# A change to a kernel

A Trainium2 kernel in raw Bass. Each change is traced through the code before it is run; then its result is given, and at the end why.

## The inputs

From the reference program:

~~~python
D_MODEL = 1024
BATCH = 1
SEQ = 1024
DEPTH = 1
HEAD_DIM = 64
N_SB_HEADS = 8
N_FOX_HEADS = 8
D_SB = N_SB_HEADS * HEAD_DIM
D_FOX = N_FOX_HEADS * HEAD_DIM
D_MIX = D_SB + D_FOX
D_IN = 3 * D_SB + 3 * D_FOX + D_MIX + N_FOX_HEADS
Q_BLOCK = 128
EPS = 1e-6
kernel_name = "hybrid_stickbreaking_fox_adaln"
_drawn_inputs = setup_inputs
def setup_inputs(seed: int = 0) -> dict:
    key = jax.random.key(seed)
    ks = jax.random.split(key, 12)
    x = jax.random.normal(ks[0], (BATCH, SEQ, D_MODEL), jnp.float32)
    c = jax.random.normal(ks[1], (BATCH, D_MODEL), jnp.float32)
    w_ada = jax.random.normal(ks[2], (DEPTH, D_MODEL, 3 * D_MODEL), jnp.float32) * (0.1 * D_MODEL ** -0.5)
    b_ada = jax.random.normal(ks[3], (DEPTH, 3 * D_MODEL), jnp.float32) * 0.02
    g_norm = 1.0 + 0.02 * jax.random.normal(ks[4], (DEPTH, D_MODEL), jnp.float32)
    w_in = jax.random.normal(ks[5], (DEPTH, D_MODEL, D_IN), jnp.float32) * (D_MODEL ** -0.5)
    b_f = (jnp.linspace(1.0, 6.0, N_FOX_HEADS, dtype=jnp.float32)[None, :]
           + 0.1 * jax.random.normal(ks[6], (DEPTH, N_FOX_HEADS), jnp.float32))
    g_grp = 1.0 + 0.02 * jax.random.normal(ks[7], (DEPTH, D_MIX), jnp.float32)
    w_out = jax.random.normal(ks[8], (DEPTH, D_MIX, D_MODEL), jnp.float32) * (D_MIX ** -0.5)
    g_final = 1.0 + 0.02 * jax.random.normal(ks[9], (D_MODEL,), jnp.float32)
    return {"x": x, "c": c, "w_ada": w_ada, "b_ada": b_ada, "g_norm": g_norm,
            "w_in": w_in, "b_f": b_f, "g_grp": g_grp, "w_out": w_out, "g_final": g_final}
def setup_inputs(seed=0):
    import zlib
    import numpy as np
    out = dict(_drawn_inputs(seed))
    spreads = {}
    factors = {'g_norm': 3.303, 'g_grp': 5.587, 'g_final': 2.848}
    for name, (base, spread) in spreads.items():
        noise = np.random.default_rng([zlib.crc32(name.encode()), seed]).standard_normal(out[name].shape)
        drawn = base * np.exp(spread * noise) if base else spread * noise
        out[name] = __import__('jax').numpy.asarray(drawn.astype(out[name].dtype))
    for name, factor in factors.items():
        out[name] = (out[name] * factor).astype(out[name].dtype)
    return out
~~~

## The kernel

This version passes the check below. Parts that the changes do not touch are left out, as marked.

~~~python
from contextlib import ExitStack
# ... lines 2 to 8 stand in the diff
    ALU = mybir.AluOpType
    ACT = mybir.ActivationFunctionType
    P = 128
    SEQ, D = x.shape
    HD = 64
    DC = D // P
    TB = SEQ // P
    HALF = 512
    NHALF = SEQ // HALF
# ... lines 18 to 38 left out
    blocks = [(0, "q"), (0, "k"), (0, "v"), (-1, "f")]
    for p in range(PAIRS):
        if p + 1 < PAIRS:
            blocks += [(p + 1, "q"), (p + 1, "k"), (p, "g"), (p + 1, "v")]
        else:
# ... lines 44 to 51 stand in the diff
    k_units = [i for i, u in enumerate(units) if u[1] == "k"]
    def w_block(p, kind):
        t, j = p % 2, p // 2
        group = 6 + t if kind == "g" else 3 * t + "qkv".index(kind)
        return w_blocks[group * (N_TYPE // P) + j]
    first_pieces = [(0, 0), (0, 1), (0, 2)]
# ... lines 58 to 66 stand in the diff
    FX_PIECE = numbered([(g, j) for g in all_units if not is_sb(g) for j in range(len(pieces(g)))])
    SB_UNIT = numbered([g for g in all_units if is_sb(g)])
# ... lines 69 to 107 left out
    x_tiles = x.rearrange("(t p) d -> t p d", p=P)
    out_tiles = out.rearrange("(t p) d -> t p d", p=P)
    ada_tiles = w_ada_t.rearrange("(n p) k -> n p k", p=P)
    wo_tiles = w_out.rearrange("(m p) n -> m p n", p=P)
    ctx = ExitStack()
    with ctx:
        def sb(name, shape, dt=fp32):
            return ctx.enter_context(nc.sbuf_tensor(name, shape, dt))
        def sem(name):
            return ctx.enter_context(nc.semaphore(name))
# ... lines 118 to 122 left out
        gate_dram = nc.dram_tensor("gate_scratch", (1, D), fp32, kind="Internal").ap()
        h_hi = sb("h_hi", [P, DC, SEQ], fp32r)
        h_lo = sb("h_lo", [P, DC, SEQ], fp32r)
# ... lines 126 to 129 left out
        def sb_with_early(name, shape, early_shapes):
            base = (nc.sbuf_base + 31) // 32 * 32
            whole = sb(name, shape, fp32r)
            size = 4
            for n in shape[1:]:
                size *= n
            assert nc.sbuf_base == base + size
            early, at = [], base
            for i, early_shape in enumerate(early_shapes):
                early.append(nc.alloc_sbuf_tensor_at(f"{name}_early{i}", early_shape, fp32, offset=at))
                at += 4 * int(np.prod(early_shape[1:]))
# ... lines 141 to 149 stand in the diff
        CUM = [work[:, 4, :], work[:, 5, :]]
        VT = work[:, 6, :]
        O_T = work[:, 7, :]
        G_T = work[:, 8, :]
        spare = sb("spare", [P, 2, HALF])
        gate_half = spare[:, 0, :]
        o_shift = spare[:, 1, :].rearrange("p (s n) -> p s n", s=2)
        ident = sb("ident", [P, P])
# ... lines 158 to 164 stand in the diff
        g_norm_sb = small[:, 48:56]
        g_grp_sb = small[:, 56:64]
        a_cols = small[:, 176:184]
        root_first = small[:, 184:185]
        ss_x = small[:, 72:80]
        rms_v = small[:, 80:96]
        rms_s = small[:, 96:112]
        rms_y = small[:, 112:128]
# ... lines 173 to 181 left out
        psum = ctx.enter_context(nc.psum_tensor("psum", [P, 8, 512], fp32))
        PROJ = [psum[:, i, :] for i in range(8)]
        SCORE = [psum[:, 2, :], psum[:, 3, :], psum[:, 4, :]]
        TRANS = [psum[:, 5, :], psum[:, 6, :]]
# ... lines 186 to 206 stand in the diff
        s_ones = sem("s_ones")
        s_wraw = sem("s_wraw")
        s_wearly = [sem(f"s_wearly{i}") for i in range(3)]
        s_fzero = sem("s_fzero")
        s_whi = sem("s_whi")
        s_wlo = sem("s_wlo")
        s_proj = sem("s_proj")
# ... lines 214 to 254 left out
        s_id = sem("s_id")
        s_gate = sem("s_gate")
        s_gst = sem("s_gst")
# ... lines 258 to 266 left out
        s_xr = [sem(f"s_xr{i}") for i in range(TB)]
# ... lines 268 to 278 stand in the diff
            if b in (2, 3):
                flat = stacks[:, 1, :, :, :].rearrange("p h s (c n) -> p (h s) c n", n=P)
                return flat[:, 2 * (b - 2)], flat[:, 2 * (b - 2) + 1]
            return w_hi[:, b % 2], w_lo[:, b % 2]
        def ada_column_of(n):
            return n // 2 + DC * (n % 2) if n < 2 * DC else n
# ... lines 285 to 297 left out
        Z = [G_T, R[0], R[1], VT, CUM[0], G_T, R[0], R[1]]
        RES = Z[STORED:] + [U[1], O_T, U[0]]
        SQUARES = U[0]
# ... lines 301 to 309 stand in the diff
            return max((m for m in range(n) if ada_slot(m) == ada_slot(n)), default=None)
        @block.sync
        def _(sp):
            sp.dma_start(CUM[0], c[0:1, :].partition_broadcast(P)).then_inc(s_c, 16)
            def load_w(b):
                sp.wait_ge(s_wlo, 1 if b == N_FIRST else b)
                sp.dma_start(w_raw[:], w_block(*blocks[b])).then_inc(s_wraw, 16)
            def load_ada(n):
                if n == 6:
                    sp.wait_ge(s_cact, 1)
# ... lines 320 to 339 stand in the diff
                slot = n % 2
                if (n - 1) // DC != n // DC and kind == "w":
                    sp.wait_ge(s_gst, 16)
                    if n > 0:
                        sp.wait_ge(s_jlo, n)
                    sp.dma_start(gate_half, gate_dram[0:1, cols].partition_broadcast(P)).then_inc(s_grow, 16)
# ... lines 346 to 392 left out
            for g in range(UNITS):
                p, i = g // STEPS, g % STEPS
# ... lines 395 to 400 stand in the diff
                    load_job(JOB_AT[p, i])
# ... lines 402 to 447 left out
        def _(pool):
# ... lines 449 to 455 left out
            def split_w(b):
                if b >= N_FIRST:
                    before = b - N_FIRST if b < N_FIRST + 2 else b - 2
                    pool.wait_ge(s_proj, unit_no[blocks[before] + (1,)] + 1)
                hi, lo = w_parts(b)
                if b >= N_FIRST:
                    pool.wait_ge(s_wraw, 16 * (b - N_FIRST + 2))
                    nc.gpsimd.tensor_scalar(hi, w_raw[:], 1.0, 1.0, ALU.mult, ALU.mult).then_inc(s_whi, 1)
                pool.wait_ge(s_whi, b + 1)
                if blocks[b][1] == "f":
                    nc.gpsimd.tensor_tensor(hi[:, :, F_LO:F_LO + 8], raw_of(b), hi[:, :, 0:8].bitcast(fp32),
                                            ALU.subtract).then_inc(s_wlo, 1)
                    return
                nc.gpsimd.tensor_tensor(lo, raw_of(b), hi.bitcast(fp32), ALU.subtract).then_inc(s_wlo, 1)
# ... lines 470 to 488 left out
            def load_y_parts(m):
# ... lines 490 to 497 left out
                elif m < 4:
                    hi, lo = y_parts(m)
                    pool.dma_start(lo, y_split_dram[m, :, 0, :]).then_inc(s_ypl[m], 16)
                    pool.dma_start(hi, y_split_dram[m, :, 1, :]).then_inc(s_ypl[m], 16)
                else:
                    pool.dma_start(stacks[:, 1, 0, 0:2, :], y_split_dram[m]).then_inc(s_ypl[m], 16)
            def load_wo(kind, half):
                rows = slice(kind * DC // 2, (kind + 1) * DC // 2)
# ... lines 506 to 526 stand in the diff
                nc.gpsimd.tensor_tensor(U[g % 2][:, 0:n - 1], U[g % 2][:, 0:n - 1], R[g % 2][:, 1:n],
                                        ALU.mult).then_inc(s_prob, 1)
# ... lines 529 to 590 left out
        def _(act):
            act.dma_start(ident[:], identity).then_inc(s_id, 16)
            act.dma_start(w_raw[:], w_block(0, "q")).then_inc(s_wraw, 16)
            act.dma_start(small[:, 24:65], const_cols).then_inc(s_const, 16)
            act.dma_start(w_early[:, 0], w_block(0, "k")).then_inc(s_wearly[0], 16)
            act.dma_start(w_early[:, 1], w_block(0, "v")).then_inc(s_wearly[1], 16)
            act.dma_start(w_f_raw[:], w_f).then_inc(s_wearly[2], 16)
# ... lines 598 to 630 stand in the diff
                st = p % 2
                cols = slice(th * HALF, (th + 1) * HALF)
                if first:
                    act.wait_ge(s_proj, u + 1)
                if kind == "k":
                    for a in range(2):
                        src = bank[a * HD:(a + 1) * HD, :]
                        if a == 0 and first or a == 1 and second:
                            nc.scalar.activation(stacks[0:HD, st, a, 1, cols], src, ACT.Copy)
                            nc.scalar.activation(stacks[HD:P, st, a, 1, cols], src,
                                                 ACT.Copy).then_inc(s_phi if a else s_phk, 1)
                    return
                if not first:
                    return
                if kind == "q":
                    nc.scalar.activation(stacks[0:HD, st, 0, 0, cols], bank[0:HD, :], ACT.Copy, scale=SCALE)
# ... lines 647 to 654 stand in the diff
                elif kind == "g":
                    if p == LAST:
                        act.wait_ge(s_wlo, len(blocks))
                    elif p >= 1:
                        act.wait_ge(s_yst, 16 * p)
                    else:
# ... lines 661 to 667 stand in the diff
                    if is_sb(g):
# ... lines 669 to 674 left out
                        bank = SCORE[(S_PIECE[g, j] - 1) % 3][:, 0:e - a]
                        nc.scalar.activation(U[g % 2][:, a:e], bank, ACT.Sigmoid)
                        nc.scalar.activation(R[g % 2][:, a:e], bank, ACT.Sigmoid, scale=-1.0).then_inc(s_sig, 1)
                if not is_sb(g):
                    n = (g % TB + 1) * P
                    act.wait_ge(s_max, FX_UNIT[g])
                    nc.scalar.activation(U[g % 2][:, 0:n], U[g % 2][:, 0:n], ACT.Exp, bias=neg_max[:, g % 2:g % 2 + 1],
                                         accum_out=row_sum[:, g % 2:g % 2 + 1]).then_inc(s_exp, 1)
            def values_out(q):
# ... lines 684 to 687 left out
                nc.scalar.activation(o_shift[a * HD:(a + 1) * HD, q % 2, :], OUT[HD:P, 0:2 * P],
                                     ACT.Copy).then_inc(s_pvs, 1)
# ... lines 690 to 695 stand in the diff
                                                bank[:, :, a * HD:(a + 1) * HD], ACT.Copy)
                last.then_inc(s_thi, 1)
            def pt_out(g):
                for j, (a, e) in enumerate(tgroups(g)):
# ... lines 700 to 703 left out
                    bank = TRANS[(n - 1) % 2][:, 0:(e - a) * P].rearrange("p (b q) -> p b q", q=P)
# ... lines 705 to 709 left out
            def last_squares():
                assert D == 2 ** (2 * (D.bit_length() // 2))
                t = TB - 1
                for half, done, sums in ((0, s_finh, ss_x[:, t:t + 1]), (1, s_fin, ss_last)):
                    act.wait_ge(done, 1 if half == 0 else TB)
                    place = (t % 2) * D + half * HALF
                    nc.scalar.activation(pt_hi[:].rearrange("p a n -> p (a n)")[:, place:place + HALF],
                                         RES[t][:, half * HALF:(half + 1) * HALF], ACT.Square, scale=D ** -0.5,
                                         accum_out=sums).then_inc(s_fsq, 1)
                act.wait_ge(s_rv, 5 + t)
                nc.scalar.activation(row_sum[:, t % 2:t % 2 + 1], row_max[:, t % 2:t % 2 + 1],
                                     ACT.Sqrt).then_inc(s_rs, 1)
            def final_square(t):
                act.wait_ge(s_fin, t + 1)
                nc.scalar.activation(pt_hi[:].rearrange("p a n -> p (a n)")[:, (t % 2) * D:(t % 2 + 1) * D], RES[t],
                                     ACT.Square, accum_out=ss_x[:, t:t + 1]).then_inc(s_fsq, 1)
# ... lines 726 to 744 stand in the diff
                nc.scalar.activation(CUM[1][0:8, :], G_T[0:8, :], ACT.Abs, bias=b_f_sb).then_inc(s_fa, 1)
                act.wait_ge(s_fa, 1)
                nc.scalar.activation(CUM[1][0:8, :], CUM[1][0:8, :], ACT.Exp, scale=-1.0).then_inc(s_fa, 1)
                act.wait_ge(s_fa, 2)
# ... lines 749 to 755 stand in the diff
                p, i = g // STEPS, g % STEPS
                u = 2 * N_FIRST + 8 * p + i // 2
                if p == LAST and i == squares_step(p) + 1:
                    act.wait_ge(s_rv, 3)
                    nc.scalar.activation(rms_s[:, 0:TB], rms_v[:, 0:TB], ACT.Sqrt).then_inc(s_rs, 1)
# ... lines 761 to 792 left out
        def _(dve):
            refined = [0]
            def inverse_root(y, v, s, t, number):
# ... lines 796 to 803 left out
                nc.vector.tensor_scalar(t, t, -0.5, 1.5, ALU.mult, ALU.add).then_inc(s_rn, 1)
                dve.wait_ge(s_rn, steps + 4)
                nc.vector.tensor_tensor(y, y, t, ALU.mult).then_inc(s_rn, 1)
                dve.wait_ge(s_rn, steps + 5)
                refined[0] += 5
# ... lines 809 to 847 stand in the diff
                dve.wait_ge(s_ada, 2 * d + 2)
                nc.vector.tensor_tensor(ada[:, d:d + 1], ada[:, d:d + 1], b_ada_sb[:, d:d + 1], ALU.add)
# ... lines 850 to 870 stand in the diff
                st = p % 2
                cols = slice(th * HALF, (th + 1) * HALF)
                if kind == "v":
                    return
                if kind == "k":
                    for a in range(2):
                        if a == 0 and first or a == 1 and second:
                            if a == 0:
                                dve.wait_ge(s_phk, k_units.index(u) + 1)
                            else:
                                dve.wait_ge(s_phi, u + 1)
                            for half in range(2):
                                last = nc.vector.tensor_tensor(
                                    stacks[half * HD:(half + 1) * HD, st, a, 2, cols], bank[a * HD:(a + 1) * HD, :],
                                    stacks[0:HD, st, a, 1, cols].bitcast(fp32), ALU.subtract)
                            if a == 1:
                                last.then_inc(s_plo, 1)
                    return
                if not first:
                    return
                dve.wait_ge(s_phi, u + 1)
                if kind == "q":
                    for a in range(2):
                        last = nc.vector.scalar_tensor_tensor(
                            out=stacks[HD:P, st, a, 0, cols], in0=bank[a * HD:(a + 1) * HD, :], scalar=SCALE,
                            in1=stacks[0:HD, st, a, 0, cols].bitcast(fp32), op0=ALU.mult, op1=ALU.subtract)
                    last.then_inc(s_plo, 1)
                elif kind == "g":
                    gate = gate_of(p)[:, cols]
                    nc.vector.scalar_tensor_tensor(out=gate, in0=bank, scalar=g_grp_sb[:, p_col(p):p_col(p) + 1],
                                                   in1=gate, op0=ALU.mult, op1=ALU.mult).then_inc(s_plo, 1)
                else:
                    nc.vector.tensor_tensor(G_T[0:8, cols], bank[0:8, :], CUM[1][0:8, cols],
                                            ALU.add).then_inc(s_plo, 1)
# ... lines 905 to 975 left out
            def forget_sums():
# ... lines 977 to 984 left out
                nc.vector.tensor_tensor_scan(CUM[0][0:8, :], G_T[0:8, :], CUM[1][0:8, :], 0.0, ALU.add,
                                             ALU.add).then_inc(s_f, 1)
            def split_y(m, source):
                hi, lo = y_parts(m)
                n = Y_SPLIT[m]
# ... lines 990 to 1026 stand in the diff
                if g + 1 < UNITS and not is_sb(g + 1):
                    inverse_sum(g + 1)
                u = 2 * N_FIRST + 8 * p + i // 2
# ... lines 1030 to 1033 left out
                    vt_out(p + 1, 0)
                if i == V_STEPS[1]:
# ... lines 1036 to 1041 stand in the diff
                        dve.wait_ge(s_tfree, T_ITEM["SS", LAST - 1, 0])
                        mean_square(rms_v[:, 0:TB], ss_o[:, 0:TB], N_TYPE)
                if p == LAST and i == squares_step(p) + 1:
                    inverse_root(rms_y[:, 0:TB], rms_v[:, 0:TB], rms_s[:, 0:TB], rms_t[:, 0:TB], 3)
# ... lines 1046 to 1108 left out
                if t >= 1:
                    final_norm(t - 1)
# ... lines 1111 to 1127 stand in the diff
                bank = PROJ[proj_bank(u)]
                cols = slice(th * HALF, (th + 1) * HALF)
                if first == 0:
                    pe.wait_ge(s_wlo, b + 1)
                    earlier = [v for v in range(u) if proj_bank(v) == proj_bank(u)]
                    if earlier:
                        before = units[earlier[-1]]
                        if before[1] == "v":
                            pe.wait_ge(s_phi, earlier[-1] + 1)
# ... lines 1137 to 1150 stand in the diff
            def scores(g):
                p, a, qb = unit(g)
# ... lines 1153 to 1190 left out
            def transpose_probs(g):
                pe.wait_ge(s_prob, g + 1)
                for j, (a, e) in enumerate(tgroups(g)):
                    bank = next_bank(("T", g, j))
                    for k in range(a, e):
                        last = nc.tensor.transpose(bank[:, (k - a) * P:(k - a + 1) * P],
                                                   U[g % 2][:, k * P:(k + 1) * P], ident[:])
                    last.then_inc(s_t, 1)
            def sum_squares(p):
                pe.wait_ge(s_sq, p + 1)
# ... lines 1201 to 1207 stand in the diff
                g = 2 * q + 1
# ... lines 1209 to 1213 left out
                for k in range(qb + 2):
                    c0 = 0 if k <= qb else P
                    for n, src in enumerate((pt_hi, pt_lo)):
                        last = nc.tensor.matmul(OUT[:, c0:2 * P], v_stack[:, p % 2, a, k, :], src[:, k, c0:2 * P],
# ... lines 1218 to 1243 left out
            def fx_part(t, pairs):
# ... lines 1245 to 1256 left out
                for half in range(2):
                    last = out_products(2 * (t % 4) + half, 1, t, half, pairs)
                    if t == TB - 1 and half == 0:
# ... lines 1260 to 1277 stand in the diff
                u = 2 * N_FIRST + 8 * p + i // 2
                if u < len(units) and (p + 1 < PAIRS or i < 4):
                    proj(u, (i % 2) * DC // 2, (i % 2 + 1) * DC // 2)
# ... lines 1281 to 1304 left out
def kernel(x, c, w_ada, b_ada, g_norm, w_in, b_f, g_grp, w_out, g_final):
    import concourse.bacc as bacc
    from concourse.bass_utils import run_bass_kernel_spmd
    def columns(v):
# ... lines 1309 to 1314 stand in the diff
        w_in[:, :128 * n_blocks].reshape(d // 128, 128, n_blocks, 128).transpose(2, 1, 0, 3))
    w_f = np.ascontiguousarray(w_in[:, 128 * n_blocks:].reshape(d // 128, 128, -1).transpose(1, 0, 2))
    b_f_rows = np.zeros((128, 1), np.float32)
    b_f_rows[:8, 0] = np.asarray(b_f).reshape(-1)
# ... lines 1319 to 1324 stand in the diff
        "in_w_blocks": w_blocks,
        "in_w_f": w_f,
        "in_w_out": np.ascontiguousarray(np.asarray(w_out)[0]),
# ... lines 1328 to 1337 left out
~~~

## The check

Each version is built for the chip and then run in the instruction-level simulator with its race detector on. The run must end, and the outputs must be finite and agree with the reference within bounds. A version can fail by a data race, a semaphore race, a deadlock, NaN or inf, wrong values, a read of memory that it has not written, or a refusal by the build. The simulator fills memory that was never written with NaN and refuses most reads of bytes that still belong to an earlier tile. The race detector takes semaphore waits and drains, with what follows from them, as order. Queue order serves between TensorE's matmuls and transposes, except in the row-tile case below; on another engine it does not order a compute instruction's write after an earlier compute instruction's read, whatever the distance. It also counts as data races, when nothing orders them, two engines on one PSUM bank and 32-partition quadrant, reads included; two matmuls from different row tiles of one tiling mode into one bank and quadrant; and two Pool instructions in which different Q7 cores both read or both write the same 16 partitions, the cores being counted from each operand's start partition. A wait on an engine's compute instruction covers its earlier compute instructions. Most reads of SBUF or PSUM bytes last written under another tensor's name are refused, padding included.

## Change 1, to the kernel above

~~~diff
--- before.py
+++ after.py
@@ -2,7 +2,7 @@
 import numpy as np
 import concourse.bass as bass
 from concourse import mybir
-def hybrid_trunk_kernel(nc, x, c, w_ada_t, const_cols, w_blocks, w_f, w_out, g_final, identity, out):
+def hybrid_trunk_kernel(nc, x, x_t, c, w_ada_t, const_cols, w_blocks, w_f, w_out, g_final, identity, out):
     fp32 = mybir.dt.float32
     fp32r = mybir.dt.float32r
     bf16 = mybir.dt.bfloat16
@@ -44,8 +44,7 @@
             blocks += [(p, "g")]
     N_FIRST = 4
     F_LO = 32
-    units = [(p, kind, h) for h in range(NHALF) for p, kind in blocks[:N_FIRST - 1]]
-    units += [(-1, "f", h) for h in range(NHALF)]
+    units = [(p, kind, h) for h in range(NHALF) for p, kind in blocks[:N_FIRST]]
     units += [(p, kind, h) for p, kind in blocks[N_FIRST:] for h in range(NHALF)]
     block_no = {b: i for i, b in enumerate(blocks)}
     unit_no = {u: i for i, u in enumerate(units)}
@@ -58,9 +57,6 @@
     for d in range(3, DC):
         first_pieces += [(1, d - 3), (0, d)]
     first_pieces += [(1, d) for d in range(DC - 3, DC)]
-    PIECE_NO = {e: i for i, e in enumerate(first_pieces)}
-    def before_piece(n, th):
-        return sum(t == th for t, _ in first_pieces[:n])
     all_units = list(range(UNITS))
     S_PIECE = numbered([(g, j) for g in all_units for j in range(len(pieces(g)))])
     SB_PIECE = numbered([(g, j) for g in all_units if is_sb(g) for j in range(len(pieces(g)))])
@@ -141,9 +137,9 @@
             assert at <= nc.sbuf_base
             return whole, early
         stacks, (w_early, ada_early) = sb_with_early("stacks", [P, 2, 2, 3, SEQ], [[P, 2, DC, P], [P, 3, SEQ]])
-        v_stack, (x_late,) = sb_with_early("v_stack", [P, 2, 2, TB, P], [[P, 4, SEQ]])
-        pt_hi = sb("pt_hi", [P, TB, 2 * P], fp32r)
-        pt_lo = sb("pt_lo", [P, TB, 2 * P], fp32r)
+        v_stack, (x_late,) = sb_with_early("v_stack", [P, 2, 2, TB, P], [[P, DC, HALF]])
+        pt_hi, (x_sq, root_diag) = sb_with_early("pt_hi", [P, TB, 2 * P], [[P, 2, HALF], [P, 2, HALF]])
+        pt_lo, (roots,) = sb_with_early("pt_lo", [P, TB, 2 * P], [[P, 2, HALF]])
         work = sb("work", [P, 9, SEQ])
         U = [work[:, 0, :], work[:, 1, :]]
         R = [work[:, 2, :], work[:, 3, :]]
@@ -158,7 +154,8 @@
         ident_bf = sb("ident_bf", [P, P], bf16)
         mask_f = sb("mask_f", [P, 2, P])
         mask_bf = sb("mask_bf", [P, 2, P], bf16)
-        ones = sb("ones", [P, 1])
+        ones_square = sb("ones", [P, P])
+        ones = ones_square[:, 0:1]
         small = sb("small", [P, 192])
         ada = small[:, 0:24]
         b_ada_sb = small[:, 24:48]
@@ -186,21 +183,23 @@
         OUT = psum[:, 7, :]
         s_const = sem("s_const")
         s_x = [sem(f"s_x{i}") for i in range(TB)]
-        s_wa = [sem(f"s_wa{i}") for i in range(7)]
+        s_xsq = sem("s_xsq")
+        s_xsum = sem("s_xsum")
+        s_diag = sem("s_diag")
+        s_rdown = sem("s_rdown")
+        s_rall = sem("s_rall")
+        s_xscaled = sem("s_xscaled")
+        s_wa = [sem(f"s_wa{i}") for i in range(9)]
         s_c = sem("s_c")
         s_csig = sem("s_csig")
         s_cact = sem("s_cact")
         s_ada = sem("s_ada")
         s_b1 = sem("s_b1")
         s_acol = sem("s_acol")
-        s_ssx = sem("s_ssx")
         s_rv = sem("s_rv")
         s_rs = sem("s_rs")
         s_rn = sem("s_rn")
-        s_xn = [sem(f"s_xn{i}") for i in range(2)]
-        s_xt = sem("s_xt")
         s_hhi = sem("s_hhi")
-        s_hf = [sem(f"s_hf{i}") for i in range(2)]
         s_hlo = sem("s_hlo")
         s_mask = sem("s_mask")
         s_maskb = sem("s_maskb")
@@ -268,11 +267,13 @@
         s_store = [sem(f"s_store{i}") for i in range(TB)]
         block = ctx.enter_context(nc.Block())
         def proj_bank(u):
-            return (2, 3, 4, 0, 1, 7, 5, 6)[u] if u < 2 * N_FIRST else u % 2
-        def x_piece_bank(n):
-            return 5 + n % 2
-        def x_tile(t):
-            return work[:, t, :] if t < 4 else x_late[:, t - 4, :]
+            return (2, 3, 4, 5, 0, 1, 7, 6)[u] if u < 2 * N_FIRST else u % 2
+        SUM_BANK = (0, 7)
+        ROOT_BANK = (1, 6)
+        def x_tile(th, d):
+            return x_late[:, d, :] if th else work[:, d // 2, (d % 2) * HALF:(d % 2 + 1) * HALF]
+        def x_room(th, d):
+            return x_late[:, d:d + 2, :] if th else work[:, d // 2, :].rearrange("p (a n) -> p a n", a=2)
         def raw_of(b):
             return (w_raw[:], w_early[:, 0], w_early[:, 1], w_f_raw[:])[b] if b < N_FIRST else w_raw[:]
         def w_parts(b):
@@ -301,9 +302,15 @@
         def gate_of(p):
             return GATE_LAST if p == LAST else G_T
         ADA_SLOTS = [VT, O_T, G_T, ada_early[:, 0, :], ada_early[:, 1, :], ada_early[:, 2, :], CUM[1]]
-        GATE_SLOTS = [1, 2, 6]
+        LATE_SLOTS = 2
+        GATE_FROM = 1
         def ada_slot(n):
-            return n % 7 if n < 2 * DC else GATE_SLOTS[(n - 2 * DC) % 3]
+            return n % 7 if n < 2 * DC else 7 + n % LATE_SLOTS
+        def ada_stage(n):
+            if n < 2 * DC:
+                return ADA_SLOTS[ada_slot(n)]
+            slot = n % LATE_SLOTS
+            return x_late[:, DC - 4 + 2 * slot:DC - 2 + 2 * slot, :].rearrange("p a n -> p (a n)")
         def ada_loads(n):
             return sum(ada_slot(m) == ada_slot(n) for m in range(n + 1))
         def ada_slot_before(n):
@@ -320,20 +327,27 @@
                 before = ada_slot_before(n)
                 if before is not None:
                     sp.wait_ge(s_ada, before + 1)
-                sp.dma_start(ADA_SLOTS[ada_slot(n)], ada_tiles[ada_column_of(n)]).then_inc(s_wa[ada_slot(n)], 16)
-            for t in range(4):
-                sp.dma_start(x_tile(t), x_tiles[t]).then_inc(s_x[t], 16)
-            for n in range(6):
+                if n >= 2 * DC:
+                    sp.wait_ge(s_xscaled, 2 * DC)
+                sp.dma_start(ada_stage(n), ada_tiles[ada_column_of(n)]).then_inc(s_wa[ada_slot(n)], 16)
+            def load_x(th, j):
+                sp.dma_start(x_room(th, 2 * j),
+                             x_t[th, 2 * j:2 * j + 2].rearrange("c p n -> p c n")).then_inc(s_x[4 * th + j], 16)
+            for j in range(4):
+                load_x(0, j)
+            for n in range(4):
                 load_ada(n)
-            for t in range(4, TB):
-                sp.dma_start(x_tile(t), x_tiles[t]).then_inc(s_x[t], 16)
-            for n in range(6, 3 * DC):
+            for j in range(4):
+                load_x(1, j)
+            for n in range(4, 2 * DC):
                 load_ada(n)
-                if n == 2 * DC - 1:
-                    load_w(N_FIRST)
-            sp.wait_ge(s_gate, 1)
-            sp.dma_start(gate_dram.rearrange("a (b p) -> p (a b)", p=P), a_cols,
-                         allow_slow_non_contiguous=True).then_inc(s_gst, 16)
+            load_w(N_FIRST)
+            for n in range(2 * DC, 2 * DC + LATE_SLOTS):
+                load_ada(n)
+            def store_gate():
+                sp.wait_ge(s_gate, 1)
+                sp.dma_start(gate_dram.rearrange("a (b p) -> p (a b)", p=P), a_cols,
+                             allow_slow_non_contiguous=True).then_inc(s_gst, 16)
             def load_job(n):
                 kind, half, m = jobs[n]
                 cols = slice(half * HALF, (half + 1) * HALF)
@@ -395,6 +409,10 @@
                 b = N_FIRST + 4 * p + i // 4 + 1
                 if i % 4 == 0 and b < len(blocks):
                     load_w(b)
+                if p == 0 and GATE_FROM <= i < GATE_FROM + DC - LATE_SLOTS:
+                    load_ada(2 * DC + LATE_SLOTS + i - GATE_FROM)
+                if p == 0 and i == GATE_FROM + DC:
+                    store_gate()
                 if (p, i) in JOB_AT:
                     if len(pending) == 2:
                         store_job(pending.pop(0))
@@ -506,21 +524,8 @@
                 cols = slice(half * HALF, (half + 1) * HALF)
                 pool.dma_start(h_lo[:, rows, cols], w_split_dram[half, 0, :, rows, :]).then_inc(s_wol[2 * kind + half], 16)
                 pool.dma_start(h_hi[:, rows, cols], w_split_dram[half, 1, :, rows, :]).then_inc(s_wol[2 * kind + half], 16)
-            def h_lo_piece(n):
-                th, d = first_pieces[n]
-                pool.wait_ge(s_hf[th], before_piece(n, th) + 1)
-                cols = slice(th * HALF, (th + 1) * HALF)
-                nc.gpsimd.tensor_tensor(h_lo[:, d, cols], spare[:, n % 2, :], h_hi[:, d, cols].bitcast(fp32),
-                                        ALU.subtract).then_inc(s_hlo, 1)
-            split_w(0)
-            split_w(1)
-            pool.wait_ge(s_rn, 5)
-            nc.gpsimd.tensor_scalar(x_tile(3), x_tile(3), rms_y[:, 3:4], 1.0, ALU.mult, ALU.mult).then_inc(s_xn[0], 1)
-            split_w(2)
-            for n in range(2 * DC):
-                h_lo_piece(n)
-                if n == 2:
-                    split_w(3)
+            for b in range(N_FIRST):
+                split_w(b)
             def sb_probs(g):
                 n = (g % TB + 1) * P
                 pool.wait_ge(s_scan, SB_UNIT[g])
@@ -598,33 +603,36 @@
             act.wait_ge(s_c, 16)
             nc.scalar.activation(CUM[1], CUM[0], ACT.Sigmoid).then_inc(s_csig, 1)
             act.wait_ge(s_ones, 1)
-            nc.scalar.activation(root_first, ones[:], ACT.Sqrt)
-            def x_squares(t):
-                act.wait_ge(s_x[t], 16)
-                if t >= 2:
-                    act.wait_ge(s_ssx, t - 1)
-                nc.scalar.activation(pt_hi[:, 4 * (t % 2):4 * (t % 2) + 4, :],
-                                     x_tile(t).rearrange("p (a n) -> p a n", a=4), ACT.Square,
-                                     accum_out=ss_x[:, t:t + 1]).then_inc(s_ssx, 1)
+            nc.scalar.activation(root_first, ones, ACT.Sqrt)
+            def x_squares(th):
+                for d in range(DC):
+                    n = th * DC + d
+                    if d % 2 == 0:
+                        act.wait_ge(s_x[n // 2], 16)
+                    if n >= 2:
+                        act.wait_ge(s_xsum, n - 1)
+                    nc.scalar.activation(x_sq[:, n % 2, :], x_tile(th, d), ACT.Square).then_inc(s_xsq, 1)
             def x_roots(h):
                 act.wait_ge(s_rv, h + 1)
                 nc.scalar.activation(rms_s[:, 4 * h:4 * h + 4], rms_v[:, 4 * h:4 * h + 4], ACT.Sqrt).then_inc(s_rs, 1)
+            def roots_down(h):
+                act.wait_ge(s_rdown, h + 1)
+                nc.scalar.activation(roots[:, h, :], psum[:, ROOT_BANK[h], :], ACT.Copy).then_inc(s_rall, 1)
+            def split_first_w(b):
+                hi = w_parts(b)[0]
+                if b == 0:
+                    act.wait_ge(s_wraw, 16)
+                else:
+                    act.wait_ge(s_wearly[b - 1], 16)
+                if blocks[b][1] == "f":
+                    act.wait_ge(s_fzero, 1)
+                    hi = hi[:, :, 0:8]
+                nc.scalar.activation(hi, raw_of(b), ACT.Copy).then_inc(s_whi, 1)
             def h_piece(n):
                 th, d = first_pieces[n]
-                act.wait_ge(s_xt, n + 1)
-                act.wait_ge(s_acol, d + 1)
-                nc.scalar.activation(h_hi[:, d, th * HALF:(th + 1) * HALF], psum[:, x_piece_bank(n), :],
-                                     ACT.Identity, scale=a_cols[:, d:d + 1],
+                act.wait_ge(s_xscaled, n + 1)
+                nc.scalar.activation(h_hi[:, d, th * HALF:(th + 1) * HALF], spare[:, n % 2, :], ACT.Identity,
                                      bias=ada[:, d:d + 1]).then_inc(s_hhi, 1)
-                if th == 0:
-                    if n >= 2:
-                        act.wait_ge(s_hlo, n - 1)
-                    nc.scalar.activation(spare[:, n % 2, :], psum[:, x_piece_bank(n), :], ACT.Identity,
-                                         scale=a_cols[:, d:d + 1], bias=ada[:, d:d + 1]).then_inc(s_hf[0], 1)
-            def normalise_x(h, tiles):
-                act.wait_ge(s_rn, 5 * (h + 1))
-                for t in tiles:
-                    nc.scalar.activation(x_tile(t), x_tile(t), ACT.Copy, scale=rms_y[:, t:t + 1]).then_inc(s_xn[h], 1)
             def proj_out(u, first=True, second=True):
                 p, kind, th = units[u]
                 bank = PROJ[proj_bank(u)]
@@ -647,8 +655,6 @@
                     nc.scalar.activation(stacks[0:HD, st, 1, 0, cols], bank[HD:P, :], ACT.Copy,
                                          scale=SCALE).then_inc(s_phi, 1)
                 elif kind == "v":
-                    if p == 0:
-                        act.wait_ge(s_ada, 2 * DC)
                     if p >= 2:
                         act.wait_ge(s_tfree, T_ITEM["SS", p - 2, 0])
                     nc.scalar.activation(VT[:, cols], bank, ACT.Copy).then_inc(s_phi, 1)
@@ -661,7 +667,6 @@
                         act.wait_ge(s_f, 4)
                     nc.scalar.activation(gate_of(p)[:, cols], bank, ACT.Sigmoid).then_inc(s_phi, 1)
                 else:
-                    act.wait_ge(s_ada, 3 * DC)
                     nc.scalar.activation(CUM[1][0:8, cols], bank[F_LO:F_LO + 8, :], ACT.Copy).then_inc(s_phi, 1)
             def scores_out(g):
                 for j, (a, e) in enumerate(pieces(g)):
@@ -690,6 +695,8 @@
             def vt_out(p, j):
                 n = T_ITEM["V", p, j]
                 act.wait_ge(s_t, n)
+                if (p, j) == (1, 0):
+                    act.wait_ge(s_ada, 3 * DC)
                 bank = TRANS[(n - 1) % 2].rearrange("p (b d) -> p b d", d=P)
                 for a in range(2):
                     last = nc.scalar.activation(v_stack[:, p % 2, a, 4 * j:4 * j + 4, 0:HD],
@@ -726,19 +733,21 @@
                 act.wait_ge(s_rv, 5 + t)
                 nc.scalar.activation(row_sum[:, t % 2:t % 2 + 1], row_max[:, t % 2:t % 2 + 1],
                                      ACT.Sqrt).then_inc(s_rs, 1)
-            for t in range(4):
-                x_squares(t)
+            split_first_w(0)
+            x_squares(0)
+            split_first_w(1)
             x_roots(0)
-            normalise_x(0, [2])
+            split_first_w(2)
+            roots_down(0)
+            split_first_w(3)
             for n in range(2 * DC):
-                if n in (1, 2):
-                    x_squares(2 * n + 2)
-                    x_squares(2 * n + 3)
-                if n == 3:
+                if first_pieces[n] == (0, 2):
+                    x_squares(1)
                     x_roots(1)
-                    normalise_x(1, [6, 7])
+                if first_pieces[n] == (1, 0):
+                    roots_down(1)
                 h_piece(n)
-            for u in range(4):
+            for u in range(N_FIRST):
                 proj_out(u)
             def forget_sums():
                 act.wait_ge(s_plo, LO_UNITS[-1, "f", 1])
@@ -749,7 +758,7 @@
                 nc.scalar.activation(CUM[1][0:8, :], CUM[1][0:8, :], ACT.Ln, bias=1.0).then_inc(s_fa, 1)
             scores_out(0)
             scores_out(1)
-            for u in range(4, 2 * N_FIRST):
+            for u in range(N_FIRST, 2 * N_FIRST):
                 proj_out(u)
             vt_out(0, 0)
             for g in range(UNITS):
@@ -809,39 +818,29 @@
             def mean_square(v, ss, n):
                 nc.vector.tensor_scalar(v, ss, 1.0 / n, EPS, ALU.mult, ALU.add).then_inc(s_rv, 1)
             def x_roots(h):
-                dve.wait_ge(s_ssx, 4 * h + 4)
-                mean_square(rms_v[:, 4 * h:4 * h + 4], ss_x[:, 4 * h:4 * h + 4], D)
+                dve.wait_ge(s_xsum, DC * (h + 1))
+                mean_square(rms_v[:, 4 * h:4 * h + 4], psum[:, SUM_BANK[h], 0:4], D)
                 dve.wait_ge(s_rv, h + 1)
                 inverse_root(rms_y[:, 4 * h:4 * h + 4], rms_v[:, 4 * h:4 * h + 4], rms_s[:, 4 * h:4 * h + 4],
                              rms_t[:, 4 * h:4 * h + 4], h + 1)
-            def normalise_x(h, tiles):
-                for t in tiles:
-                    nc.vector.tensor_scalar(x_tile(t), x_tile(t), rms_y[:, t:t + 1], None,
-                                            ALU.mult).then_inc(s_xn[h], 1)
-            def split_first_w(b):
-                hi = w_parts(b)[0]
-                if b == 0:
-                    dve.wait_ge(s_wraw, 16)
-                else:
-                    dve.wait_ge(s_wearly[b - 1], 16)
-                if blocks[b][1] == "f":
-                    dve.wait_ge(s_fzero, 1)
-                    hi = hi[:, :, 0:8]
-                nc.vector.tensor_copy(hi, raw_of(b)).then_inc(s_whi, 1)
-            nc.vector.memset(ones[:], 1.0).then_inc(s_ones, 1)
+                for t in range(4):
+                    last = nc.vector.tensor_scalar(root_diag[:, h, t * P:(t + 1) * P], ident[:],
+                                                   rms_y[:, 4 * h + t:4 * h + t + 1], None, ALU.mult)
+                last.then_inc(s_diag, 1)
+            nc.vector.memset(ones_square[:], 1.0).then_inc(s_ones, 1)
             nc.vector.memset(ss_o, 0.0).then_inc(s_ones, 1)
+            dve.wait_ge(s_id, 16)
+            nc.vector.tensor_copy(ident_bf[:], ident[:]).then_inc(s_maskb, 1)
+            dve.wait_ge(s_mask, 3)
+            nc.vector.tensor_copy(mask_bf[:], mask_f[:]).then_inc(s_maskb, 1)
             dve.wait_ge(s_csig, 1)
             nc.vector.tensor_tensor(CUM[0], CUM[0], CUM[1], ALU.mult).then_inc(s_cact, 1)
             dve.wait_ge(s_cact, 1)
             def ada_column(n):
-                stage = ADA_SLOTS[ada_slot(n)]
+                stage = ada_stage(n)
                 dve.wait_ge(s_wa[ada_slot(n)], 16 * ada_loads(n))
-                if n >= 2:
-                    dve.wait_ge(s_ada, n - 1)
                 col = ada_column_of(n)
-                nc.vector.tensor_tensor_reduce(out=pt_lo[:, 4 * (n % 2):4 * (n % 2) + 4, :],
-                                               in0=stage.rearrange("p (a n) -> p a n", a=4),
-                                               in1=CUM[0].rearrange("p (a n) -> p a n", a=4), scale=1.0, scalar=0.0,
+                nc.vector.tensor_tensor_reduce(out=stage, in0=stage, in1=CUM[0], scale=1.0, scalar=0.0,
                                                op0=ALU.mult, op1=ALU.add,
                                                accum_out=ada[:, col:col + 1]).then_inc(s_ada, 1)
             def norm_columns(d):
@@ -850,21 +849,25 @@
                 nc.vector.scalar_tensor_tensor(out=a_cols[:, d:d + 1], in0=ada[:, DC + d:DC + d + 1],
                                                scalar=b_ada_sb[:, DC + d:DC + d + 1], in1=g_norm_sb[:, d:d + 1],
                                                op0=ALU.add, op1=ALU.mult).then_inc(s_acol, 1)
-            for b in range(N_FIRST):
-                split_first_w(b)
             dve.wait_ge(s_const, 16)
             nc.vector.tensor_scalar(b_ada_sb[:, DC:2 * DC], b_ada_sb[:, DC:2 * DC], 1.0, None,
                                     ALU.add).then_inc(s_b1, 1)
-            x_roots(0)
-            normalise_x(0, range(2))
             dve.wait_ge(s_b1, 1)
-            def h_piece(n):
+            def scale_x(n):
+                th, d = first_pieces[n]
+                dve.wait_ge(s_rall, th + 1)
+                dve.wait_ge(s_acol, d + 1)
+                if n >= 2:
+                    dve.wait_ge(s_hlo, n - 1)
+                nc.vector.scalar_tensor_tensor(out=spare[:, n % 2, :], in0=x_tile(th, d), scalar=a_cols[:, d:d + 1],
+                                               in1=roots[:, th, :], op0=ALU.mult, op1=ALU.mult).then_inc(s_xscaled, 1)
+            def h_lo_piece(n):
                 th, d = first_pieces[n]
                 dve.wait_ge(s_hhi, n + 1)
-                if n >= 2:
-                    dve.wait_ge(s_hlo, n - 1)
-                nc.vector.tensor_scalar(spare[:, n % 2, :], psum[:, x_piece_bank(n), :],
-                                        a_cols[:, d:d + 1], ada[:, d:d + 1], ALU.mult, ALU.add).then_inc(s_hf[1], 1)
+                cols = slice(th * HALF, (th + 1) * HALF)
+                nc.vector.scalar_tensor_tensor(out=h_lo[:, d, cols], in0=spare[:, n % 2, :], scalar=ada[:, d:d + 1],
+                                               in1=h_hi[:, d, cols].bitcast(fp32), op0=ALU.add,
+                                               op1=ALU.subtract).then_inc(s_hlo, 1)
             def proj_out(u, first=True, second=True):
                 p, kind, th = units[u]
                 bank = PROJ[proj_bank(u)]
@@ -990,37 +993,31 @@
                 nc.vector.tensor_copy(hi, source).then_inc(s_yhi, 1)
                 dve.wait_ge(s_yhi, n)
                 nc.vector.tensor_tensor(lo, source, hi.bitcast(fp32), ALU.subtract).then_inc(s_ylo, 1)
-            for n, (th, d) in enumerate(first_pieces):
-                if th == 0:
-                    ada_column(2 * d)
-                    ada_column(2 * d + 1)
-                    norm_columns(d)
-                    continue
-                if d == 0:
+            def columns(d):
+                ada_column(2 * d)
+                ada_column(2 * d + 1)
+                norm_columns(d)
+            x_roots(0)
+            columns(0)
+            scale_x(0)
+            columns(1)
+            h_lo_piece(0)
+            scale_x(1)
+            columns(2)
+            h_lo_piece(1)
+            for n in range(2, 2 * DC):
+                if first_pieces[n] == (1, 0):
                     x_roots(1)
-                    normalise_x(1, [4, 5])
-                h_piece(n)
-            for n in range(2 * DC, 2 * DC + 4):
-                ada_column(n)
-            proj_out(0)
-            proj_out(1)
-            dve.wait_ge(s_id, 16)
-            nc.vector.tensor_copy(ident_bf[:], ident[:]).then_inc(s_maskb, 1)
-            dve.wait_ge(s_mask, 3)
-            nc.vector.tensor_copy(mask_bf[:], mask_f[:]).then_inc(s_maskb, 1)
-            proj_out(3)
+                scale_x(n)
+                if first_pieces[n][0] == 0 and first_pieces[n][1] + 1 < DC:
+                    columns(first_pieces[n][1] + 1)
+                h_lo_piece(n)
+            for u in (0, 1, 3):
+                proj_out(u)
             scores_out(0)
             scores_out(1)
-            for n in range(2 * DC + 4, 3 * DC):
-                ada_column(n)
-            proj_out(4)
-            proj_out(6)
-            proj_out(7)
-            dve.wait_ge(s_ada, 3 * DC)
-            dve.wait_ge(s_hlo, 2 * DC)
-            nc.vector.scalar_tensor_tensor(out=a_cols[:], in0=ada[:, 2 * DC:3 * DC], scalar=1.0,
-                                           in1=b_ada_sb[:, 2 * DC:3 * DC], op0=ALU.add,
-                                           op1=ALU.add).then_inc(s_gate, 1)
+            for u in (4, 5, 7):
+                proj_out(u)
             vt_out(0, 0)
             for g in range(UNITS):
                 p, i = g // STEPS, g % STEPS
@@ -1036,6 +1033,13 @@
                     vt_out(p, 1)
                 if g % 2 == 0 and g >= 2:
                     values_out(g // 2 - 1)
+                if p == 0 and GATE_FROM <= i < GATE_FROM + DC:
+                    ada_column(2 * DC + i - GATE_FROM)
+                if p == 0 and i == GATE_FROM + DC:
+                    dve.wait_ge(s_ada, 3 * DC)
+                    nc.vector.scalar_tensor_tensor(out=a_cols[:], in0=ada[:, 2 * DC:3 * DC], scalar=1.0,
+                                                   in1=b_ada_sb[:, 2 * DC:3 * DC], op0=ALU.add,
+                                                   op1=ALU.add).then_inc(s_gate, 1)
                 if p >= 1 and i == squares_step(p):
                     squares_out(p - 1)
                     if p == LAST:
@@ -1111,17 +1115,43 @@
         @block.tensor
         def _(pe):
             pe.wait_ge(s_id, 16)
-            def transpose_x(n):
+            def sum_x_squares(th):
+                for d in range(DC):
+                    pe.wait_ge(s_xsq, th * DC + d + 1)
+                    for t in range(4):
+                        last = nc.tensor.matmul(psum[:, SUM_BANK[th], t:t + 1],
+                                                x_sq[:, d % 2, t * P:(t + 1) * P], ones,
+                                                start=(d == 0 and t == 0), stop=(d == DC - 1 and t == 3))
+                    last.then_inc(s_xsum, 1)
+            def spread_roots(th):
+                pe.wait_ge(s_diag, th + 1)
+                nc.tensor.matmul(psum[:, ROOT_BANK[th], :], ones_square[:], root_diag[:, th, :], start=True,
+                                 stop=True).then_inc(s_rdown, 1)
+            def first_piece(n):
                 th, d = first_pieces[n]
-                if n in (PIECE_NO[0, 0], PIECE_NO[1, 0]):
-                    pe.wait_ge(s_xn[th], 4)
-                if n >= 2:
-                    before = first_pieces[n - 2][0]
-                    pe.wait_ge(s_hf[before], before_piece(n - 1, before))
-                for t in range(4):
-                    last = nc.tensor.transpose(psum[:, x_piece_bank(n), t * P:(t + 1) * P],
-                                               x_tile(4 * th + t)[:, d * P:(d + 1) * P], ident[:])
-                last.then_inc(s_xt, 1)
+                cols = slice(th * HALF, (th + 1) * HALF)
+                pe.wait_ge(s_hhi, n + 1)
+                if (th, d) == (1, 0):
+                    pe.wait_ge(s_rall, 2)
+                last = None
+                for b in range(N_FIRST):
+                    u = N_FIRST * th + b
+                    bank = PROJ[proj_bank(u)]
+                    if n == 0:
+                        pe.wait_ge(s_wlo, b + 1)
+                    hi, lo = (w[:, d, :] for w in w_parts(b))
+                    nc.tensor.matmul(bank, hi, h_hi[:, d, cols], start=(d == 0), stop=False)
+                    if blocks[b][1] != "f":
+                        nc.tensor.matmul(bank, lo, h_hi[:, d, cols], start=False, stop=False)
+                    if d == DC - 1:
+                        pe.wait_ge(s_hlo, n + 1)
+                        nc.tensor.matmul(bank, hi, h_lo[:, d, cols], start=False, stop=True).then_inc(s_proj, 1)
+                if d == DC - 1:
+                    return
+                pe.wait_ge(s_hlo, n + 1)
+                for b in range(N_FIRST):
+                    bank = PROJ[proj_bank(N_FIRST * th + b)]
+                    nc.tensor.matmul(bank, w_parts(b)[0][:, d, :], h_lo[:, d, cols], start=False, stop=False)
             def proj(u, first, last_chunk):
                 p, kind, th = units[u]
                 b = block_no[p, kind]
@@ -1137,14 +1167,9 @@
                         else:
                             pe.wait_ge(s_plo, LO_UNITS[before])
                 for c_ in range(first, last_chunk):
-                    if u in (0, N_FIRST - 1):
-                        pe.wait_ge(s_hlo, PIECE_NO[th, c_] + 1)
                     hi, lo = (w[:, c_, :] for w in w_parts(b))
                     nc.tensor.matmul(bank, hi, h_hi[:, c_, cols], start=(c_ == 0), stop=False)
-                    last = nc.tensor.matmul(bank, hi, h_lo[:, c_, cols], start=False,
-                                            stop=(kind == "f" and c_ == DC - 1))
-                    if kind == "f":
-                        continue
+                    nc.tensor.matmul(bank, hi, h_lo[:, c_, cols], start=False, stop=False)
                     last = nc.tensor.matmul(bank, lo, h_hi[:, c_, cols], start=False, stop=(c_ == DC - 1))
                 if last_chunk == DC:
                     last.then_inc(s_proj, 1)
@@ -1201,7 +1226,7 @@
                 bank = next_bank(("SS", p, 0))
                 squares = SQUARES if p == LAST else VT
                 for t in range(TB):
-                    last = nc.tensor.matmul(bank[:, t:t + 1], squares[:, t * P:(t + 1) * P], ones[:], start=True, stop=True)
+                    last = nc.tensor.matmul(bank[:, t:t + 1], squares[:, t * P:(t + 1) * P], ones, start=True, stop=True)
                 last.then_inc(s_t, 1)
             def values(q):
                 p, a, qb = unit(2 * q)
@@ -1260,18 +1285,18 @@
                         last.then_inc(s_oph, 1)
                 if pairs[-1] == PAIRS // 2 - 1:
                     last.then_inc(s_op, 1)
-            transpose_x(0)
-            transpose_x(1)
-            for n, (th, d) in enumerate(first_pieces):
-                if n + 2 < 2 * DC:
-                    transpose_x(n + 2)
-                for k in range(3):
-                    proj(3 * th + k, d, d + 1)
-            proj(6, 0, DC)
+            pe.wait_ge(s_ones, 1)
+            sum_x_squares(0)
+            spread_roots(0)
+            for n in range(2 * DC):
+                if first_pieces[n] == (0, 2):
+                    sum_x_squares(1)
+                if first_pieces[n] == (1, 0):
+                    spread_roots(1)
+                first_piece(n)
             pe.wait_ge(s_maskb, 2)
             scores(0)
             scores(1)
-            proj(7, 0, DC)
             transpose_v(0, 0)
             for g in range(UNITS):
                 p, i = g // STEPS, g % STEPS
@@ -1309,6 +1334,7 @@
         return np.ascontiguousarray(np.asarray(v).reshape(-1, 128).T)
     x = np.asarray(x)
     batch, seq, d = x.shape
+    x_t = np.ascontiguousarray(x[0].reshape(2, seq // 2, d // 128, 128).transpose(0, 2, 3, 1))
     w_in = np.asarray(w_in)[0]
     n_blocks = w_in.shape[1] // 128
     w_blocks = np.ascontiguousarray(
@@ -1319,6 +1345,7 @@
     consts = np.ascontiguousarray(np.concatenate([columns(b_ada), columns(g_norm), columns(g_grp), b_f_rows], 1))
     arrays = {
         "in_x": np.ascontiguousarray(x[0]),
+        "in_x_t": x_t,
         "in_c": np.ascontiguousarray(c),
         "in_w_ada_t": np.ascontiguousarray(np.asarray(w_ada)[0].T),
         "in_consts": consts,
~~~

### Trace

1. The diff hunk by hunk.
- Signature and host: adds `x_t`, shape [2, 8, 128, 512].
- `units`: f joins the first block, so units 0..3 are q,k,v,f of half 0 and 4..7 those of half 1. `PIECE_NO` goes.
- SBUF: `x_late` becomes [P,8,512]; `x_sq` and `root_diag` lie on `pt_hi`, `roots` on `pt_lo`; `ones` grows to [P,P].
- Semaphores: `s_xsq, s_xsum, s_diag, s_rdown, s_rall, s_xscaled` are new, `s_ssx, s_xn, s_xt, s_hf` go, and `s_wa` has 9.
- Banks: `proj_bank` is (2,3,4,5,0,1,7,6), `SUM_BANK` (0,7), `ROOT_BANK` (1,6).
- Ada staging: gate columns move to `x_late` rows 4..7.
- SP: x loads by `(th, j)`; six of the eight gate loads and `store_gate` move into the unit loop.
- Pool: only four `split_w` remain at the start.
- ACT: squares, roots, `split_first_w`, and `h_piece` from `spare`; two waits on `s_ada` go; one is added in `vt_out`.
- DVE: `scale_x`, `h_lo_piece`, `columns`, in-place `ada_column`, gate work in the loop.
- PE: `sum_x_squares`, `spread_roots`, `first_piece`; `proj` is simplified.

2. Early overlays. `pt_hi` is 8·256·4 = 8192 bytes per partition; `x_sq` and `root_diag` take 4096 each. `roots` takes 4096 of 8192 in `pt_lo`. `x_late` takes 8·512·4 = 16384, exactly `v_stack`. `assert at <= nc.sbuf_base` holds for all three. `ones` adds 508 bytes; no total can be formed from the printed lines, and the growth is small.

3. First squares, half 0. ACT runs `x_sq[:, n % 2, :]`, waiting at n = 2 for `s_xsum` ≥ 1 and at n = 7 for 6. PE waits `s_xsq` ≥ d+1 and raises `s_xsum` once per d. Does one `start` serve four columns? `start=(d == 0 and t == 0)` clears the bits of bank 0. The Trainium skill's PSUM page says a matmul without the flag then overwrites where the bit is clear, so columns 1..3 get their first values, and later d add. The sums are right.

4. Roots, half 0. DVE waits `s_xsum` ≥ 8, and `mean_square` raises `s_rv` to 1. ACT's `x_roots(0)` waits `s_rv` ≥ 1, and the inverse root follows; `dve.wait_ge(s_rn, steps + 5)` precedes the read of `rms_y` for `root_diag`. PE waits `s_diag` ≥ 1, writes bank 1, and ACT's `roots_down(0)` waits `s_rdown` ≥ 1. Are the earlier waits on ACT reachable? `split_first_w(1)` and (2) wait on DMAs only; (3) follows `roots_down(0)` and waits `s_fzero`, whose producer is not printed.

5. The order of pieces, from `first_pieces`: n = 0,1,2 are (0,0),(0,1),(0,2); n = 3 is (1,0); n = 4 is (0,3); n = 5 is (1,1); n = 12 is (0,7); n = 15 is (1,7).

6. Pieces 0 and 1. DVE: `x_roots(0)`, `columns(0)`, `scale_x(0)`, `columns(1)`, `h_lo_piece(0)`, `scale_x(1)`, `columns(2)`, `h_lo_piece(1)`. ACT's `h_piece(0)` waits `s_xscaled` ≥ 1 and raises `s_hhi` to 1; `h_piece(1)` raises it to 2. DVE's waits `s_hhi` ≥ 1 and ≥ 2 are met, so `s_hlo` reaches 2. PE's `first_piece(0)` and (1) wait for `s_hhi` and `s_hlo` up to 2, so PE arrives at n = 2.

7. Piece 2, the moved half-1 statistics. On ACT, `if first_pieces[n] == (0, 2)` is true at n = 2, so `x_squares(1)` then `x_roots(1)` come before `h_piece(2)`. PE likewise runs `sum_x_squares(1)` before `first_piece(2)`. Those squares complete: `s_x[4..7]` are loaded after only four ada loads, and `s_xsum` climbs to 16. ACT's next instruction stream is `act.wait_ge(s_rv, h + 1)`, which for h = 1 needs `s_rv` ≥ 2.

8. Who raises `s_rv` to 2? Only `mean_square` is printed as doing so. DVE calls it for half 1 inside `x_roots(1)`, under `if first_pieces[n] == (1, 0)`, at n = 3. Before that, DVE's n = 2 trip runs `scale_x(2)` (`s_xscaled` becomes 3), `columns(3)`, then `h_lo_piece(2)`, which executes `dve.wait_ge(s_hhi, n + 1)`, that is `s_hhi` ≥ 3.

9. Who raises `s_hhi` to 3? ACT's `h_piece(2)`, queued behind `x_roots(1)`. So ACT waits for `s_rv` = 2, which sits on DVE behind the wait for `s_hhi` = 3, which sits on ACT behind the wait for `s_rv` = 2.

10. Could a left-out line lift `s_rv` earlier? `inverse_root` has omitted lines, but the later thresholds count one per statistic: 1 and 2 for the halves, 3 at `squares_step`, `5 + t` for the last tiles. An increment inside the first inverse root would already have unsettled the passing kernel's wait of h + 1 for half 1. Could `s_hhi` have another source? `h_lo_piece(n)` relies on exactly n + 1, so one per piece is intended. In the old code ACT took `x_roots(1)` at n == 3 and the half-0 residue was on Pool, so DVE reached its own `x_roots(1)` without waiting for ACT's piece 2. Here the residue moved to DVE, and ACT's root moved ahead of piece 2. The cycle closes.

11. Other engines at that point. PE stands in `first_piece(2)` on `s_hhi` ≥ 3. SP can run its ada loads only until slot reuse: n = 15 needs column 8, which DVE never reaches. None can release ACT or DVE.

12. Remaining places, briefly. Banks 0 and 1 are reused by units 4 and 5 only after half 0's roots; banks 7 and 6 are guarded by `pe.wait_ge(s_rall, 2)`. `spare` reuse is covered by `s_hlo` ≥ n-1, which follows `s_hhi` ≥ n-1.

13. Removed `s_ada` waits. ACT's write of `VT` follows `s_proj` ≥ 3, and that of `CUM[1]` follows `s_proj` ≥ 4. Both come after the `s_hlo` of (0,7), issued by DVE after columns 14 and 15, so both would be covered.

14. Gate stage. `x_late` rows 4..7 are the `v_stack[:, 1]` half; loads wait `s_xscaled` ≥ 16, and `vt_out(1, 0)` on ACT waits `s_ada` ≥ 24. DVE waits the same at i = 9; its place relative to its own `vt_out(1, 0)` rests on `V_STEPS`, not printed.

15. Operands. `scale_x` reads only SBUF with a [P,1] pointer scalar; `mean_square` reads one PSUM input on VectorE; in-place `tensor_tensor_reduce` has the same start for in and out. Nothing here points to a refusal ahead of the run.

16. Weighing. The ACT/DVE cycle at n = 2 is met on every schedule, since both queues are in order and each wait precedes the other's release. It comes before any attention work, and no race was found in the portion that executes. The forecast is that the run stops with ACT at `s_rv` ≥ 2 and DVE at `s_hhi` ≥ 3.

Verdict before the run: it deadlocks (chance of passing: 2 in 100).

### Result

The version deadlocked.

~~~text
DeadlockException: Deadlock detected!
simulate(): machine quiescent with 45 timeline(s) still parked — deadlock:
  core 0 I-1109: parked on SemWait { wait: SyncWait { sync_type: semaphore, id: 130, ant_name: Some("s_rv"), wait_mode: sem_ge_imm, wait_value: Some(2), wait_reg: None }, receive_overhead_ns: 8 }
  core 0 I-2670: parked on SemWait { wait: SyncWait { sync_type: semaphore, id: 133, ant_name: Some("s_hhi"), wait_mode: sem_ge_imm, wait_value: Some(3), wait_reg: None }, receive_overhead_ns: 7 }
[cut]
~~~

## Trying a fix

Steps 7 to 9 found this. I-1109, parked on `s_rv` with wait_value 2, is ACT's `x_roots(1)`; I-2670, parked on `s_hhi` with 3, fits DVE's `h_lo_piece(2)`, though PE waits likewise. The rest is cut. ACT's root must follow `h_piece(2)`.

~~~diff
--- before.py
+++ after.py
@@ -744,6 +744,6 @@
                 if first_pieces[n] == (0, 2):
                     x_squares(1)
+                if first_pieces[n] == (1, 0):
                     x_roots(1)
-                if first_pieces[n] == (1, 0):
                     roots_down(1)
                 h_piece(n)
~~~

ACT now issues `h_piece(2)` before waiting for `s_rv` = 2, so DVE passes `h_lo_piece(2)` and reaches its own `x_roots(1)`; PE then passes piece 2 and spreads the roots. Counts stay as they were. The remaining risk is a later fault never yet reached: `CUM[0]` is read by gate columns up to i = 8 and overwritten in DVE's `forget_sums`, whose call is not printed. The cycle itself should be gone. Chance of passing: 76 in 100.

The patched version passed the check.

The run confirms that the cycle is gone and that nothing behind it fails the check; the patched version was not run on a chip. The patch cures the fault and adds no wait. It gives up only the place of ACT's root before piece 2; the squares and PE's sums stay there. The forecast's worry about `CUM[0]` rested on the unprinted call of `forget_sums`, and the check found no fault there.

## Why change 1 failed

The Trainium skill's ScalarE and VectorE queues are strict FIFO, so an increment queued behind an unmet wait cannot release the other engine; its hang guide names unsatisfiable waits as a cause. Before the change, ACT's root stood at n == 3 and Pool took half 0's residues, so DVE reached its own root without a wait on ACT's piece 2. A chip would hang too (not run).

The trace in hindsight. The forecast was right, by the real cause. Steps 7 to 9 decided it, and they hold. Step 10's dismissal of an unseen increment rested on left-out lines of `inverse_root`; the parked wait settles it. Step 4 left the producer of `s_fzero` open and step 14 the place of DVE's `vt_out(1, 0)`; the patched version, which differs from the failing one only in the moved root, passes, and so settles both for the simulator.

To carry over. When a change moves a wait or an increment within an engine's queue or to another engine, write the in-order queues side by side, and check that no wait's increment sits behind a wait whose own increment stands later in the waiting engine's queue, directly or through a third engine.
